# A change to a kernel

A Trainium2 kernel in raw Bass. Each change is traced through the code before it is run; then its result is given, and at the end why.

## The inputs

From the reference program:

~~~python
D_MODEL = 1024
BATCH = 1
SEQ = 512
DEPTH = 2
N_MIXERS = 2
N_RG_LAYERS = (DEPTH + 1) // 2
N_NSA_LAYERS = DEPTH // 2
RMS_EPS = 1e-6
D_FF = 4 * D_MODEL
D_RNN = D_MODEL
RG_BLOCKS = 4
RG_BLOCK_W = D_RNN // RG_BLOCKS
CONV_W = 4
RG_C = 8.0
N_HEADS = 16
HEAD_DIM = D_MODEL // N_HEADS
N_KV_GROUPS = 4
HEADS_PER_GROUP = N_HEADS // N_KV_GROUPS
CMP_LEN = 32
CMP_STRIDE = 16
CMP_RATIO = CMP_LEN // CMP_STRIDE
SLC_LEN = 64
N_SELECT = 16
WINDOW = 512
Q_BLOCK = 128
Q_COLS = N_HEADS * HEAD_DIM
KV_COLS = N_KV_GROUPS * HEAD_DIM
GATE_COLS = 3 * N_HEADS
NSA_IN_COLS = Q_COLS + 6 * KV_COLS + GATE_COLS
ALIBI_MAX = 8.0
NEG_INF = -1e30
FORCE_BONUS = 1e4
CHUNK = 64
D_FF_2 = 2816
NORM_EPS = 1e-6
A_HEADS = 4
A_QK_DIM = 64
A_V_DIM = 2 * A_QK_DIM
A_WIDTH = A_HEADS * A_V_DIM
A_COLS = 3 * A_WIDTH
B_HEAD_DIM = 64
B_WIDTH = D_MODEL - A_WIDTH
B_HEADS = B_WIDTH // B_HEAD_DIM
B_DECAY_RANK = 64
B_A_RANK = 64
B_GATE_RANK = 128
B_VRES_RANK = 32
B_LN_EPS = 64e-5
C_HEADS = 4
def setup_inputs(seed=0):
    out = dict(first_inputs(seed))
    for name, value in second_inputs(seed + 1).items():
        if name != "x":
            out[name + "_2"] = value
    return out
def setup_inputs(seed=0):
    import zlib
    import numpy as np
    out = dict(_drawn_inputs(seed))
    spreads = {}
    factors = {'rg_b_a': 34.253,
     'rg_b_x': 8.0,
     'nsa_b_gate': 8.0,
     'nsa_pe_k': 64.0,
     'nsa_pe_v': 5.154,
     'rwkv_w_up_2': 6.517}
    for name, (base, spread) in spreads.items():
        noise = np.random.default_rng([zlib.crc32(name.encode()), seed]).standard_normal(out[name].shape)
        drawn = base * np.exp(spread * noise) if base else spread * noise
        out[name] = __import__('jax').numpy.asarray(drawn.astype(out[name].dtype))
    for name, factor in factors.items():
        out[name] = (out[name] * factor).astype(out[name].dtype)
    return out
~~~

## The kernel

This version passes the check below. Parts that the changes do not touch are left out, as marked.

~~~python
from contextlib import ExitStack
import math
import concourse.bass as bass
from concourse import mybir
F32 = mybir.dt.float32
F32R = mybir.dt.float32r
ACT = mybir.ActivationFunctionType
ALU = mybir.AluOpType
AX = mybir.AxisListType
P = 128
S = 512
D = 1024
KT = D // P
QT = S // P
CH = 2048
# ... lines 16 to 25 left out
def build(nc, a, out):
    ctx = ExitStack()
    with ctx:
        def sb(name, shape, dt=F32):
            return ctx.enter_context(nc.sbuf_tensor(name, shape, dt))
        def sem(name):
            return ctx.enter_context(nc.semaphore(name))
        x = sb("x", [P, KT, S])
        raw = sb("raw", [P, 2, CH])
        whi = sb("whi", [P, 2, CH], F32R)
        wlo = sb("wlo", [P, 2, CH], F32R)
        split_zone = sb("split_zone", [P, 24 * S])
        zone = nc.sbuf_base - 24 * S * 4
        h_hi = nc.alloc_sbuf_tensor_at("h_hi", [P, KT, S], F32R, offset=zone)
        h_lo = nc.alloc_sbuf_tensor_at("h_lo", [P, KT, S], F32R, offset=zone + 8 * S * 4)
        u_hi = nc.alloc_sbuf_tensor_at("u_hi", [P, 4, S], F32R, offset=zone + 16 * S * 4)
        u_lo = nc.alloc_sbuf_tensor_at("u_lo", [P, 4, S], F32R, offset=zone + 20 * S * 4)
        fsum = sb("fsum", [P, KT, S])
        tmp = sb("tmp", [P, 8, S])
        ident = sb("ident", [P, P])
        ones = sb("ones", [P, P])
        par = sb("par", [P, 3, P])
        eps = sb("eps", [P, 4])
        rstd = sb("rstd", [P, S])
# ... lines 50 to 52 left out
        pbank = [ctx.enter_context(nc.psum_tensor(f"bank{i}", [P, S], F32)) for i in range(8)]
# ... lines 54 to 57 left out
        lo_ready = sem("lo_ready")
        tiles_out = sem("tiles_out")
        done = {k: sem(f"{k}_done") for k in ("pe", "act", "dve", "pool")}
# ... lines 61 to 70 left out
        added = sem("added")
        silu_done = sem("silu_done")
        scaled = sem("scaled")
        f_sq = sem("f_sq")
        f_add = sem("f_add")
        f_sum = sem("f_sum")
        f_root = sem("f_root")
        x_new = sem("x_new")
        f_scaled = sem("f_scaled")
        n_sq = sem("n_sq")
        n_add = sem("n_add")
        n_sum = sem("n_sum")
        n_root = sem("n_root")
# ... lines 84 to 89 stand in the diff
        w_hi, w_lo = sem("w_hi"), sem("w_lo")
        LEFT, RIGHT = slice(0, S // 2), slice(S // 2, S)
        s_pe = sem("s_pe")
        s_act = sem("s_act")
        s_dve = sem("s_dve")
        s_pool = sem("s_pool")
        def at(c, i, k):
            return c if i is None else i * k + c
        def chain(ins):
            act_chain(ins)
# ... lines 100 to 107 left out
        where = {}
# ... lines 109 to 129 left out
        FFN = {}
# ... lines 131 to 140 left out
        PG = dict(mix=0, ffn=16, final=32, conv_w=40, conv_b=72, b_a=80, b_x=88, lam=96)
        PN2, PMU, PSUB, PVEC = 0, 96, 110, 0
        def gain(sec, i):
            return par[:, sec, i:i + 1]
        PLAN = [("setup",), ("norm", None, 0, PG["mix"]), ("rg",), ("norm", None, 0, PG["ffn"]), ("ffn", "f0")]
# ... lines 146 to 148 left out
        owed = ("x", 0, PG["final"], 1.0)
        for l in range(2):
# ... lines 151 to 156 left out
            owed = ("f", 1, n2 + 5 * KT, 0.5)
# ... lines 158 to 210 left out
        before = [0]
        landed = []
        for n, (parts, outs) in enumerate(stream):
            before.append(before[-1] + outs)
            landed.append((landed[n - 2] if n > 1 else 0) + 16 * (1 if parts is None else len(parts)))
        TOTAL = len(stream)
        ffn_base, k = {}, 0
        for step in PLAN:
            if step[0] == "ffn":
                ffn_base[step[1]] = k
# ... lines 221 to 226 stand in the diff
            if stage and (always or (kinds[stage] not in ("norm", "post", "store")
                                     and kinds[stage - 1] != "norm")):
                for k in ("pe", "act", "dve", "pool"):
                    e.wait_ge(done[k], stage)
        def leave(e, k):
            e.drain().then_inc(done[k], 1)
        def load_chunk(e, n, i, dn, dt, src=None):
            parts = stream[n][0] if src is None else [(whole(src.shape[1], src.shape[2]), src)]
            if n >= 2:
                e.wait_ge(lo_ready, at(n - 1, i, dn))
            for dst, s in parts:
                e.dma_start(dst(n % 2), s).then_inc(loaded[n % 2], 16)
        def act_hi(e, n, i=None, dn=0, dt=0):
# ... lines 240 to 242 left out
            if n >= 2:
                e.wait_ge(tiles_out, at(before[n - 1], i, dt))
            e.activation(whi[:, n % 2, :], raw[:, n % 2, :], ACT.Copy).then_inc(hi_ready, 1)
        def dve_lo(e, n, i=None, dn=0, dt=0):
# ... lines 247 to 249 left out
            e.tensor_tensor(wlo[:, n % 2, :], raw[:, n % 2, :], whi[:, n % 2, :].bitcast(F32),
                            ALU.subtract).then_inc(lo_ready, 1)
        def three(pe, o, w_hi, w_lo, r_hi, r_lo, first, last):
            pe.matmul(o, w_hi, r_hi, start=first, stop=False)
            pe.matmul(o, w_hi, r_lo, start=False, stop=False)
            return pe.matmul(o, w_lo, r_hi, start=False, stop=last)
        def pe_chunk(pe, n, kt, mt, hi, lo, outs, free=None, i=None, dn=0, k0=0, first=True, last=True, off=0, ready=True):
            s = n % 2
            if ready:
                pe.wait_ge(lo_ready, at(n + 1, i, dn))
            for m in range(mt):
# ... lines 261 to 266 left out
                ins.then_inc(tiles_out, 1)
        def pe_rows(pe, n, half, outs, free=None, behind=None):
            s = n % 2
            pe.wait_ge(lo_ready, n + 1)
            for t in range(QT):
# ... lines 272 to 280 left out
                ins.then_inc(tiles_out, 1)
                if behind:
                    behind(t)
        def ffn_walk(e, name, gu, dn):
            f = FFN[name]
            G, per = f["groups"], f["gu"] + 1
            n0 = where[name]
# ... lines 288 to 307 left out
        def after_down(name, g):
            gu = FFN[name]["gu"]
            return before[where[name]] + 2 * gu * (g + 2) + 8 * (g + 1)
        def sp_ffn(e, name):
            f = FFN[name]
            def gu(g, n, i, dn, dt):
# ... lines 314 to 318 left out
        def pe_ffn(pe, name, stage):
            f, b, bs = FFN[name], ffn_base[name], swi_base[name]
            def gu(g, n, i, dn, dt):
                half = 4 * (g % 2)
                for c in range(f["gu"]):
                    def free(m):
                        pe.wait_ge(added, at(8 * (b + g) + 2 * c + m - 3, i, 16))
                        if g == 1 and f["swiglu"] and 2 * c + m == 1:
                            pe_sum(pe, stage)
                        if g == 1 and 2 * c + m == 3:
                            pe.wait_ge(n_root, norm_no[stage])
                    if g == 0:
                        if c == 0:
                            pe_first(pe, n, stage, f["swiglu"])
                        continue
                    pe_chunk(pe, n + c, KT, 2, h_hi, h_lo, lambda m: pbank[half + 2 * c + m][:, :], free, i, dn)
            def down(g, n, i, dn, dt):
                half = 4 * (g % 2)
                pe.wait_ge(ulo_done, at(2 * (b + g) + 2, i, 4))
# ... lines 338 to 344 stand in the diff
            def gu(g, n, i, dn, dt):
                if f["swiglu"]:
                    if g > 0:
                        act_hi(e, n + 2, i, dn, dt)
                    for j in range(2):
                        e.wait_ge(gate_done, at(2 * (b + g) + j + 1, i, 4))
                        e.activation(tmp[:, j, :], tmp[:, j, :], ACT.Silu).then_inc(silu_done, 1)
                for j in range(2):
                    u = 2 * (g % 2) + j
                    e.wait_ge(*((prod_done, at(2 * (bs + g) + j + 1, i, 4)) if f["swiglu"] else
                                (gate_done, at(2 * (b + g) + j + 1, i, 4))))
                    if g > 0:
                        e.wait_ge(tiles_out, at(after_down(name, g - 2), i, dt))
                    if f["swiglu"]:
                        e.activation(u_hi[:, u, :], tmp[:, 2 + j, :], ACT.Copy).then_inc(uhi_done, 1)
                    else:
# ... lines 361 to 363 left out
                        e.activation(u_hi[:, u, :], tmp[:, j, :], ACT.Square).then_inc(uhi_done, 1)
                if g > 0 or not f["swiglu"]:
                    act_hi(e, n + f["gu"] + 1, i, dn, dt)
            def down(g, n, i, dn, dt):
                if i is None and g == f["groups"] - 2:
                    e.preload_act_table_set(LOGEXP)
                if i is not None or g < f["groups"] - 1:
                    act_hi(e, n + 2, i, dn, dt)
            if f["swiglu"]:
                e.preload_act_table(ACT.Silu)
            ffn_walk(e, name, gu, down)
        def pool_ffn(e, name):
            b = swi_base[name]
            def gu(g, n, i, dn, dt):
                for j in range(2):
                    e.wait_ge(silu_done, at(2 * (b + g) + j + 1, i, 4))
                    e.tensor_tensor(tmp[:, j, :], tmp[:, j, :], rstd[:, :], ALU.mult).then_inc(scaled, 1)
# ... lines 381 to 386 stand in the diff
            e.wait_ge(n_root, norm_no[stage])
            def gu(g, n, i, dn, dt):
                half = 4 * (g % 2)
                for j in range(2):
                    e.wait_ge(tiles_out, at(before[n] + j + 1, i, dt))
                    if f["swiglu"]:
                        if g > 0:
                            e.wait_ge(prod_done, at(2 * (bs + g - 1) + j + 1, i, 4))
                        ins = e.tensor_tensor(tmp[:, j, :], pbank[half + j][:, :], rstd[:, :], ALU.mult)
# ... lines 396 to 401 left out
                if f["swiglu"]:
                    if g > 0:
                        dve_lo(e, n + 2, i, dn, dt)
                    for j in range(2):
                        e.wait_ge(tiles_out, at(before[n + 1] + j + 1, i, dt))
# ... lines 407 to 409 left out
                        e.tensor_tensor(tmp[:, 2 + j, :], pbank[half + 2 + j][:, :], tmp[:, j, :], ALU.mult)\
                            .then_inc(prod_done, 1)
                for j in range(2):
                    e.wait_ge(uhi_done, at(2 * (b + g) + j + 1, i, 4))
                    u = 2 * (g % 2) + j
                    e.tensor_tensor(u_lo[:, u, :], tmp[:, 2 + j, :], u_hi[:, u, :].bitcast(F32),
                                    ALU.subtract).then_inc(ulo_done, 1)
                if g == 0 and not f["swiglu"]:
                    dve_lo(e, n + f["gu"] + 1, i, dn, dt)
# ... lines 419 to 425 stand in the diff
                    if b + g > 0 or i is not None:
                        e.wait_ge(added, at(8 * (b + g) + m + 1, i, 16))
                    src = pbank[half + m % 4]
                    if f["swiglu"] and g == 0:
                        e.tensor_copy(dst[:, m, :], src[:, :]).then_inc(added, 1)
                    elif final and m == KT - 1 and not early_lo(stage):
                        e.tensor_tensor(dst[:, m, LEFT], dst[:, m, LEFT], src[:, LEFT], ALU.add).then_inc(tail_a, 1)
                        e.tensor_tensor(dst[:, m, RIGHT], dst[:, m, RIGHT], src[:, RIGHT], ALU.add).then_inc(added, 1)
                    else:
                        e.tensor_tensor(dst[:, m, :], dst[:, m, :], src[:, :], ALU.add).then_inc(added, 1)
                    if final and early_lo(stage) and m >= 2:
# ... lines 437 to 442 stand in the diff
        acc = tmp[:, 7, :]
        NSUM, NTOK = pbank[7][:, :], pbank[6][:, 0:QT]
        LOGEXP = "natural_log_exp_and_others"
        TOKENS = ("nsa", "even", "odd")
        def final(e, stage, k):
            kind = PLAN[stage - 1][0]
            if kind == "setup":
                e.wait_ge(added, k + 1)
            elif kind == "ffn":
                name = PLAN[stage - 1][1]
                e.wait_ge(added, 8 * (ffn_base[name] + FFN[name]["groups"]) + k + 1)
            elif kind in ("rg", "nsa", "even"):
                e.wait_ge(out_taken, KT * sum(s_[0] in ("rg", "nsa", "even") for s_ in PLAN[:stage - 1]) + k + 1)
            elif kind == "odd":
                e.wait_ge(od_dve, 20 * 3 + 12 + k + 1)
            else:
                e.wait_ge(x_new, KT * owed_no[stage - 1] + k + 1)
        def owes(stage):
            return PLAN[stage - 1][0] in ("ffn", "rg", "nsa", "even", "odd") and ends[stage - 1] < TOTAL
        def early_lo(stage):
            return PLAN[stage + 1][0] == "norm" and PLAN[stage + 1][1] is None
        WARM = 6
        def owed_bank(stage, part):
            swiglu = PLAN[stage - 1][0] == "ffn" and FFN[PLAN[stage - 1][1]]["swiglu"]
            return pbank[(5 if swiglu else 3) - (part == RIGHT)][:, part]
        def piece(t, n, q):
            return t[:, n % 2, q * 512:q * 512 + 512]
        def act_hi_piece(e, stage, q):
            n = ends[stage - 1] + 1
            e.wait_ge(loaded[n % 2], landed[n])
            e.wait_ge(tiles_out, before[n - 1])
            e.activation(piece(whi, n, q), piece(raw, n, q), ACT.Copy).then_inc(hi_ready if q == 3 else w_hi, 1)
        def dve_lo_piece(e, stage, q):
            n = ends[stage - 1] + 1
            if q == 3:
                e.wait_ge(hi_ready, n + 1)
            else:
                e.wait_ge(w_hi, 3 * owed_no[stage] + q + 1)
            e.tensor_tensor(piece(wlo, n, q), piece(raw, n, q), piece(whi, n, q).bitcast(F32), ALU.subtract)\
                .then_inc(lo_ready if q == 3 else w_lo, 1)
        def square(e, src, k, taken, n, signal):
            if k >= 3:
                e.wait_ge(taken, n + max(1, k - 3))
            e.activation(tmp[:, 4 + k % 3, :], src[:, k, :], ACT.Square).then_inc(signal, 1)
# ... lines 487 to 492 stand in the diff
            for k in range(KT - 1):
                final(e, stage, k)
                square(e, src, k, f_add, 4 * j, f_sq)
            k = KT - 1
            e.wait_ge(f_add, 4 * j + k - 3)
            e.wait_ge(tail_a, j + 1)
            e.activation(tmp[:, 4 + k % 3, LEFT], src[:, k, LEFT], ACT.Square).then_inc(f_sqa, 1)
            final(e, stage, k)
            e.activation(tmp[:, 4 + k % 3, RIGHT], src[:, k, RIGHT], ACT.Square).then_inc(f_sq, 1)
            for i, part in enumerate((LEFT, RIGHT)):
                e.wait_ge(f_sum, 2 * j + i + 1)
                chain(e.activation(rstd[:, part], owed_bank(stage, part), ACT.Ln, bias=eps[:, 0:1], scale=1.0 / D))
                e.activation(rstd[:, part], rstd[:, part], ACT.Exp, scale=-0.5).then_inc(f_root, 1)
# ... lines 506 to 512 stand in the diff
                e.activation(h_hi[:, 0, LEFT], x[:, 0, LEFT], ACT.Copy, scale=gain(sec, g0)).then_inc(n_hi_a, 1)
                act_hi_piece(e, stage, 0)
                for k in range(KT):
                    e.wait_ge(x_new, KT * owed_no[stage] + k + 1)
                    if k == 0:
                        e.activation(h_hi[:, 0, RIGHT], x[:, 0, RIGHT], ACT.Copy, scale=gain(sec, g0)).then_inc(n_hi, 1)
                    else:
                        act_high_tile(e, stage, k)
                    if k in (2, 4, 6):
                        act_hi_piece(e, stage, k // 2)
                    e.activation(fsum[:, k, :], x[:, k, :], ACT.Square).then_inc(n_sq, 1)
# ... lines 524 to 529 left out
            elif kind == "setup":
# ... lines 531 to 539 left out
                for k in range(KT):
                    e.activation(fsum[:, k, :], x[:, k, :], ACT.Square).then_inc(n_sq, 1)
            else:
# ... lines 543 to 547 left out
                e.wait_ge(tiles_out, before[ends[stage - 1]])
# ... lines 549 to 566 left out
            ins = e.activation(rstd[:, :], rstd[:, :], ACT.Exp, scale=-0.5)
            if token:
                ins = e.activation(rstat[:, QT:2 * QT], rstat[:, 0:QT], ACT.Exp, scale=-0.5)
            ins.then_inc(n_root, 1)
            if token:
                e.wait_ge(n_root, j + 1)
            if root_first and kind != "setup":
                act_hi(e, ends[stage - 1] + 3)
        def walks_two(stage):
# ... lines 576 to 581 stand in the diff
                    e.wait_ge(f_add, 4 * j + k - 1)
                e.tensor_tensor(acc, tmp[:, 4, :] if k == 1 else acc, tmp[:, 4 + k % 3, :], ALU.add).then_inc(f_add, 1)
        def pool_norm(e, stage):
            j = norm_no[stage]
            if PLAN[stage][1] is not None:
                pool_owed(e, stage)
                e.wait_ge(n_add, 7 * j + 7)
                return
            if PLAN[stage - 1][0] == "setup":
                for k in range(1, 4):
                    e.wait_ge(n_sq, k + 1)
                    if k > 1:
                        e.wait_ge(n_add, k - 1)
                    e.tensor_tensor(acc, fsum[:, 0, :] if k == 1 else acc, fsum[:, k, :], ALU.add)\
                        .then_inc(n_add, 5 if k == 3 else 1)
                return
            for k in range(1, KT):
                e.wait_ge(n_sq, KT * j + k + 1)
# ... lines 600 to 606 stand in the diff
                pe.wait_ge(f_sq, KT * j + 6)
                pe.matmul(out, ones[:, :], tmp[:, 6, part], start=True, stop=False)
                pe.wait_ge(f_sq, KT * j + 7)
                pe.matmul(out, ones[:, :], tmp[:, 4, part], start=False, stop=False)
                pe.wait_ge(f_add, 4 * j + 4)
                pe.matmul(out, ones[:, :], acc[:, part], start=False, stop=False)
                if part == LEFT:
                    pe.wait_ge(f_sqa, j + 1)
                else:
                    pe.wait_ge(f_sq, KT * j + 8)
                pe.matmul(out, ones[:, :], tmp[:, 5, part], start=False, stop=True).then_inc(f_sum, 1)
            if PLAN[stage][0] == "norm":
                n = ends[stage - 1]
                pe.wait_ge(lo_ready, n + 1)
                for r in range(WARM):
                    pe.matmul(pbank[6][:, :], whi[:, n % 2, 0:P], whi[:, n % 2, 0:S], start=True, stop=True)
        def pe_sum(pe, stage):
            j = norm_no[stage - 1]
            pe.wait_ge(n_add, 7 * j + 7)
            if PLAN[stage - 2][0] == "setup":
                pe.matmul(NSUM, ones[:, :], acc, start=True, stop=False)
                for k in range(4, KT):
                    pe.wait_ge(n_sq, k + 1)
# ... lines 630 to 635 left out
            pe.matmul(NSUM, ones[:, :], acc, start=True, stop=True).then_inc(n_sum, 1)
        def lo_tile(e, stage, k):
            sec, g0 = PLAN[stage][2:4]
            e.wait_ge(n_hi, KT * norm_no[stage] + k + 1)
            e.scalar_tensor_tensor(h_lo[:, k, :], x[:, k, :], gain(sec, g0 + k), h_hi[:, k, :].bitcast(F32),
                                   ALU.mult, ALU.subtract).then_inc(n_lo, 1)
        def dve_owed_tile(e, stage, k, chain, then=None):
            kind, sec, g0, scale = PLAN[stage][1]
            if kind == "x":
                e.scalar_tensor_tensor(x[:, k, :], x[:, k, :], gain(sec, g0 + k), rstd[:, :], ALU.mult, ALU.mult)\
                    .then_inc(x_new, 1)
                if then:
                    then()
                return
            e.scalar_tensor_tensor(tmp[:, k % 4, :], fsum[:, k, :], gain(sec, g0 + k), rstd[:, :],
                                   ALU.mult, ALU.mult).then_inc(f_scaled, 1)
            if then:
                then()
            e.wait_ge(f_scaled, KT * (owed_no[stage] - 1) + k + 1)
            e.scalar_tensor_tensor(x[:, k, :], tmp[:, k % 4, :], scale, x[:, k, :], ALU.mult, ALU.add)\
                .then_inc(x_new, 1)
        def dve_owed_first(e, stage):
            kind, sec, g0, scale = PLAN[stage][1]
            j, f = owed_no[stage], kind == "f"
            nsec, n0 = PLAN[stage][2:4]
            def scaled_part(part):
                if f:
                    e.scalar_tensor_tensor(tmp[:, 0, part], fsum[:, 0, part], gain(sec, g0), rstd[:, part],
                                           ALU.mult, ALU.mult).then_inc(f_scaled_a if part == LEFT else f_scaled, 1)
            def new_part(part):
                done = x_new_a if part == LEFT else x_new
                if f:
                    e.wait_ge(*((f_scaled_a, j) if part == LEFT else (f_scaled, KT * (j - 1) + 1)))
                    e.scalar_tensor_tensor(x[:, 0, part], tmp[:, 0, part], scale, x[:, 0, part], ALU.mult, ALU.add)\
                        .then_inc(done, 1)
                else:
                    e.scalar_tensor_tensor(x[:, 0, part], x[:, 0, part], gain(sec, g0), rstd[:, part], ALU.mult,
                                           ALU.mult).then_inc(done, 1)
            def low_part(part):
                e.wait_ge(*((n_hi_a, j + 1) if part == LEFT else (n_hi, KT * norm_no[stage] + 1)))
                e.scalar_tensor_tensor(h_lo[:, 0, part], x[:, 0, part], gain(nsec, n0), h_hi[:, 0, part].bitcast(F32),
                                       ALU.mult, ALU.subtract).then_inc(n_lo_a if part == LEFT else n_lo, 1)
            e.wait_ge(f_root, 2 * j + 1)
            scaled_part(LEFT)
            new_part(LEFT)
            e.wait_ge(f_root, 2 * j + 2)
            scaled_part(RIGHT)
            if f:
                low_part(LEFT)
            new_part(RIGHT)
            if not f:
# ... lines 687 to 697 stand in the diff
                dve_lo_piece(e, stage, 3)
                j = norm_no[stage]
                for k in range(1, KT):
                    e.wait_ge(n_sq, KT * j + k + 1)
                    if k > 1:
                        e.wait_ge(n_add, 7 * j + k - 1)
                    e.tensor_tensor(acc, fsum[:, 0, :] if k == 1 else acc, fsum[:, k, :], ALU.add).then_inc(n_add, 1)
# ... lines 705 to 708 left out
            else:
# ... lines 710 to 718 left out
                for k in range(6 if PLAN[stage - 1][0] == "ffn" else 4, KT):
                    lo_tile(e, stage, k)
                dve_lo(e, ends[stage - 1] + 1)
            if walks_two(stage):
                for c in (2, 3):
                    dve_lo(e, ends[stage - 1] + c)
        def dve_post(e, stage, chain):
            e.wait_ge(f_root, 2 * owed_no[stage] + 2)
            for k in range(KT):
                dve_owed_tile(e, stage, k, chain)
        def pe_first(pe, n, stage, both=True):
# ... lines 730 to 741 stand in the diff
                    w = k * 256 + m * P
                    ins = three(pe, pbank[2 * c + m][:, cut], whi[:, s, w:w + P], wlo[:, s, w:w + P], h_hi[:, k, cut],
                                h_lo[:, k, cut], k == 0 and cut != RIGHT, k == KT - 1)
                    if k == KT - 1:
                        ins.then_inc(tiles_out, 1)
            if PLAN[stage - 2][0] == "setup":
                for k in range(KT):
# ... lines 749 to 755 left out
            if PLAN[stage - 1][1] is None:
                for k in range(KT):
                    part(0, k)
                    if k == 4 and not both:
                        pe_sum(pe, stage)
                if both:
                    for k in range(KT):
                        part(1, k)
# ... lines 764 to 776 stand in the diff
                part(1, k)
        xrows = fsum[:, :, :].rearrange("p t n -> p (t n)").rearrange("p (q c) -> p q c", q=QT)
        prow = arena[:, 0:S].rearrange("p (r n) -> p r n", n=P)
        def vec(v, n):
            return v.rearrange("(r n) -> r n", n=P) if n == 1 else v.rearrange("l (r n) -> (l r) n", n=P)
        ROWS = [(0, PG["mix"], vec(a["norm_mix"], 2)), (0, PG["ffn"], vec(a["norm_ffn"], 2)),
                (0, PG["final"], vec(a["norm_final"], 1)), (0, PG["conv_w"], vec(a["rg_conv_w"][0], 2)),
# ... lines 784 to 803 left out
        def pe_setup(pe):
# ... lines 805 to 811 left out
            pe.wait_ge(const_in, 16 * sum(r == 0 for r, _, _ in ROWS))
            pe.wait_ge(added, 1)
            pe.transpose(pbank[0][:, 0:P], prow[:, 0, :], ident[:, :]).then_inc(setup_par, 1)
            pe.wait_ge(const2_in, 16 * sum(r > 0 for r, _, _ in ROWS))
            pe.wait_ge(added, 4)
# ... lines 817 to 825 left out
        def take_x(e, k):
            e.wait_ge(setup_pe, k + 1)
            src, dst = pbank[k][:, :], x[:, k, :]
            ins = e.tensor_copy(dst, src) if k < 4 else e.activation(dst, src, ACT.Copy)
            ins.then_inc(added, 1)
# ... lines 831 to 843 left out
        def take_store(e, half, q, signal):
            e.wait_ge(store_pe, 4 * half + q + 1)
            dst = orows[:, q, half * 512:half * 512 + 512]
            src = pbank[STORE_BANKS[half][q]][:, :]
            ins = e.activation(dst, src, ACT.Copy) if signal is store_act else e.tensor_copy(dst, src)
            ins.then_inc(signal, 1)
# ... lines 850 to 855 left out
        def sp_store(e, stage):
            for half in range(2):
                for q in range(QT):
                    if half == 1 and q % 2:
                        e.wait_ge(store_dve, q // 2 + 1)
                    else:
                        e.wait_ge(store_act, 4 + q // 2 + 1 if half else q + 1)
# ... lines 863 to 878 left out
        def dve_out(e, name, add, stage=None):
            n = where[name]
            for m in range(KT):
                e.wait_ge(tiles_out, before[n] + m + 1)
# ... lines 883 to 920 left out
        def pe_rg(pe, stage):
            n0 = where["rg_in"]
# ... lines 923 to 943 left out
            for c in range(4):
                def free(m):
                    pe.wait_ge(rg_sig, 8 + 2 * c + m + 1)
# ... lines 947 to 960 left out
        def act_rg(e, chain):
# ... lines 962 to 968 left out
            def gates(i):
                g, b = RG_EV[i]
                for m in range(2):
                    t = 2 * b + m
                    gate_tile_done(e, i, m)
                    e.activation((RR, GI)[g][:, t, :], pbank[2 * (i % 4) + m][:, :], ACT.Sigmoid,
                                 bias=gain(0, PG[("b_a", "b_x")[g]] + t)).then_inc(rg_sig, 1)
# ... lines 976 to 980 left out
            def tap(t):
                e.wait_ge(rg_ev, t + 1)
                e.activation(XB[:, t, :], PX[:, t % 2, 0:S], ACT.Identity, scale=gain(0, PG["conv_w"] + t),
                             bias=gain(0, PG["conv_b"] + t)).then_inc(rg_tap, 1)
            n0 = where["rg_in"]
# ... lines 986 to 1053 left out
        def dve_rg(e, stage, chain):
            n0, ng, ny = where["rg_in"], where["rg_gates"], where["rg_y"]
# ... lines 1056 to 1311 left out
        def pe_nsa(pe, stage):
# ... lines 1313 to 1337 left out
            n0 = where["nsa_in"]
            t = 0
            for c in range(10):
                def free(m):
                    if t + m >= 8:
                        pe.wait_ge(na_ev, t + m - 7)
                    if c == 7:
                        pe.wait_ge(*((na_gate, 1) if m == 0 else (na_act, 4)))
# ... lines 1346 to 1466 left out
        def act_nsa(e, chain):
            n0 = where["nsa_in"]
# ... lines 1469 to 1472 left out
            def exps(n, q):
                w = slice(Q_AT[q], Q_AT[q] + (q + 1) * P)
                for hd in range(2):
                    s_ = prob[n % 2][hd][:, w]
# ... lines 1477 to 1556 left out
        def dve_nsa(e, stage, chain):
            n0 = where["nsa_in"]
            dst = [zc[:, j, :] for j in range(4)] + [qT[:, j, :] for j in range(8)] + [ksT[:, 0, :], ksT[:, 1, :],
# ... lines 1560 to 1776 left out
        def pe_even(pe, stage):
            n0 = where["even_a"]
            t = 0
            for c in range(6):
                def free(m):
                    if t + m >= 8:
                        pe.wait_ge(ev_q, t + m - 7)
                    if c == 2 and m == 1:
                        pe_sum(pe, stage)
# ... lines 1786 to 1876 left out
        def act_even(e, chain):
            n0 = where["even_a"]
# ... lines 1879 to 1889 left out
            def exps(u):
                nk = (u % QT + 1) * P
                e.wait_ge(dsc_dve, u + 1)
                for m in range(2):
                    s_ = prob_d(u, m)[:, 0:nk]
# ... lines 1895 to 1957 left out
        def dve_even(e, stage, chain):
            n0 = where["even_a"]
# ... lines 1960 to 1967 left out
            dst = [qa[:, j, :] for j in range(4)] + [ka[:, j, :] for j in range(4)]
# ... lines 1969 to 2457 left out
        def do_fr(e, ins, name, p, chain=True):
# ... lines 2459 to 2461 left out
        def do_bk(e, ins, name, p, chain=True):
# ... lines 2463 to 2500 left out
        def dve_tok(e, p, name):
            src, dst, b = (("t_al", tokA, 0), ("t_v", tokV, 4))[name == "tokV"]
# ... lines 2503 to 2936 left out
~~~

## The check

Each version is built for the chip and then run in the instruction-level simulator with its race detector on. The run must end, and the outputs must be finite and agree with the reference within bounds. A version can fail by a data race, a semaphore race, a deadlock, NaN or inf, wrong values, a read of memory that it has not written, or a refusal by the build. The simulator fills memory that was never written with NaN and refuses most reads of bytes that still belong to an earlier tile. The race detector takes semaphore waits and drains, with what follows from them, as order. Queue order serves between TensorE's matmuls and transposes, except in the row-tile case below; on another engine it does not order a compute instruction's write after an earlier compute instruction's read, whatever the distance. It also counts as data races, when nothing orders them, two engines on one PSUM bank and 32-partition quadrant, reads included; two matmuls from different row tiles of one tiling mode into one bank and quadrant; and two Pool instructions in which different Q7 cores both read or both write the same 16 partitions, the cores being counted from each operand's start partition. A wait on an engine's compute instruction covers its earlier compute instructions. Most reads of SBUF or PSUM bytes last written under another tensor's name are refused, padding included.

## Change 1, to the kernel above

~~~diff
--- before.py
+++ after.py
@@ -84,6 +84,8 @@
         n_hi = sem("n_hi")
         n_lo = sem("n_lo")
         tail_a = sem("tail_a")
+        half_out, half_added, half_sq, half_sum = sem("half_out"), sem("half_added"), sem("half_sq"), sem("half_sum")
+        x_new_b, f_scaled_b, n_hi_b, n_lo_b = sem("x_new_b"), sem("f_scaled_b"), sem("n_hi_b"), sem("n_lo_b")
         f_sqa = sem("f_sqa")
         f_scaled_a, x_new_a = sem("f_scaled_a"), sem("x_new_a")
         n_hi_a, n_lo_a = sem("n_hi_a"), sem("n_lo_a")
@@ -221,6 +223,9 @@
                 k += FFN[step[1]]["groups"]
         norm_no = {i: sum(s_[0] == "norm" for s_ in PLAN[:i]) for i in range(len(PLAN))}
         owed_no = {i: sum(s_[0] in ("norm", "post") and s_[1] is not None for s_ in PLAN[:i]) for i in range(len(PLAN))}
+        def halves(stage):
+            return PLAN[stage][0] == "norm" and PLAN[stage][1] is not None and PLAN[stage - 1][0] == "ffn"
+        halves_no = {i: sum(halves(s_) for s_ in range(1, i)) for i in range(len(PLAN))}
         swi_base = {n_: b_ - sum(FFN[m_]["groups"] for m_ in FFN if not FFN[m_]["swiglu"]) for n_, b_ in ffn_base.items()}
         def enter(e, stage, always=False):
             kinds = [s_[0] for s_ in PLAN]
@@ -338,7 +343,27 @@
                 def free(m):
                     if m > 3:
                         pe.wait_ge(added, at(8 * (b + g) + m + 5, i, 16))
+                if i is None and g == f["groups"] - 1 and halves(stage + 1):
+                    down_halves(n, half, 2 * (g % 2), free)
+                    return
                 pe_chunk(pe, n, 2, 8, u_hi, u_lo, lambda m: pbank[half + m % 4][:, :], free, i, dn, k0=2 * (g % 2))
+            def down_halves(n, half, k0, free):
+                pe.wait_ge(lo_ready, n + 1)
+                def tile(m, cut):
+                    for k in range(2):
+                        c = k * KT * P + m * P
+                        ins = three(pe, pbank[half + m % 4][:, cut], whi[:, n % 2, c:c + P], wlo[:, n % 2, c:c + P],
+                                    u_hi[:, k0 + k, cut], u_lo[:, k0 + k, cut], k == 0 and cut != RIGHT, k == 1)
+                    return ins
+                for m in range(4):
+                    tile(m, slice(0, S)).then_inc(tiles_out, 1)
+                for m in range(4, 8):
+                    free(m)
+                    tile(m, LEFT).then_inc(half_out, 1)
+                for m in range(4, 8):
+                    tile(m, RIGHT).then_inc(tiles_out, 1)
+                    if m == 4:
+                        pe_half_sum(pe, stage + 1, LEFT)
             ffn_walk(pe, name, gu, down)
         def act_ffn(e, name):
             f, b, bs = FFN[name], ffn_base[name], swi_base[name]
@@ -381,6 +406,14 @@
             def down(g, n, i, dn, dt):
                 pass
             ffn_walk(e, name, gu, down)
+        def late_right(e, stage, m):
+            name = PLAN[stage][1]
+            f, g = FFN[name], FFN[name]["groups"] - 1
+            n = where[name] + f["gu"] * (g + 1) + g
+            e.wait_ge(tiles_out, before[n] + m + 1)
+            e.wait_ge(added, 8 * (ffn_base[name] + g) + m + 1)
+            e.tensor_tensor(f["dst"][:, m, RIGHT], f["dst"][:, m, RIGHT], pbank[4 * (g % 2) + m - 4][:, RIGHT], ALU.add)\
+                .then_inc(added, 1)
         def dve_ffn(e, name, stage):
             f, b, bs = FFN[name], ffn_base[name], swi_base[name]
             dst = f["dst"]
@@ -419,7 +452,8 @@
             def down(g, n, i, dn, dt):
                 final = i is None and g == f["groups"] - 1
                 half = 4 * (g % 2)
-                for m in range(8):
+                by_halves = final and halves(stage + 1)
+                for m in range(4 if by_halves else 8):
                     if m == 4 and not final:
                         dve_lo(e, n + 1, i, dn, dt)
                     e.wait_ge(tiles_out, at(before[n] + m + 1, i, dt))
@@ -437,6 +471,15 @@
                         lo_tile(e, stage + 1, m - 2)
                     if final and not early_lo(stage) and m == 1:
                         dve_lo(e, n + 1)
+                if by_halves:
+                    hj = halves_no[stage + 1]
+                    for m in range(4, 8):
+                        e.wait_ge(half_out, 4 * hj + m - 3)
+                        e.wait_ge(added, 8 * (b + g) + m + 1)
+                        e.tensor_tensor(dst[:, m, LEFT], dst[:, m, LEFT], pbank[half + m - 4][:, LEFT], ALU.add)\
+                            .then_inc(tail_a if m == 7 else half_added, 1)
+                    late_right(e, stage, 4)
+                    late_right(e, stage, 5)
                 if not final and (i is not None or g < f["groups"] - 2 or early_lo(stage)):
                     dve_lo(e, n + 2, i, dn, dt)
             ffn_walk(e, name, gu, down)
@@ -487,6 +530,48 @@
         def act_high_tile(e, stage, k):
             sec, g0 = PLAN[stage][2:4]
             e.activation(h_hi[:, k, :], x[:, k, :], ACT.Copy, scale=gain(sec, g0 + k)).then_inc(n_hi, 1)
+        def act_root(e, stage, chain, i, part):
+            e.wait_ge(f_sum, 2 * owed_no[stage] + i + 1)
+            chain(e.activation(rstd[:, part], owed_bank(stage, part), ACT.Ln, bias=eps[:, 0:1], scale=1.0 / D))
+            e.activation(rstd[:, part], rstd[:, part], ACT.Exp, scale=-0.5).then_inc(f_root, 1)
+        def act_halves(e, stage, chain):
+            src = x if PLAN[stage][1][0] == "x" else fsum
+            j, hj = owed_no[stage], halves_no[stage]
+            sec, g0 = PLAN[stage][2:4]
+            def right(k):
+                final(e, stage, k)
+                e.activation(tmp[:, 3 if k == 7 else k, RIGHT], src[:, k, RIGHT], ACT.Square).then_inc(f_sq, 1)
+            def high(k, part, signal):
+                e.activation(h_hi[:, k, part], x[:, k, part], ACT.Copy, scale=gain(sec, g0 + k)).then_inc(signal, 1)
+            for k in range(4):
+                final(e, stage, k)
+                e.activation(tmp[:, k, :], src[:, k, :], ACT.Square).then_inc(f_sq, 1)
+            for k in range(4, 7):
+                e.wait_ge(half_added, 3 * hj + k - 3)
+                e.activation(tmp[:, k, LEFT], src[:, k, LEFT], ACT.Square).then_inc(half_sq, 1)
+            e.wait_ge(f_add, 4 * j + 3)
+            e.wait_ge(tail_a, j + 1)
+            e.activation(tmp[:, 3, LEFT], src[:, 7, LEFT], ACT.Square).then_inc(f_sqa, 1)
+            right(4)
+            right(5)
+            act_root(e, stage, chain, 0, LEFT)
+            right(6)
+            e.wait_ge(x_new_a, j + 1)
+            high(0, LEFT, n_hi_a)
+            right(7)
+            act_hi_piece(e, stage, 0)
+            e.wait_ge(x_new_b, hj + 1)
+            high(1, LEFT, n_hi_b)
+            act_root(e, stage, chain, 1, RIGHT)
+            for k in range(KT):
+                e.wait_ge(x_new, KT * j + k + 1)
+                if k < 2:
+                    high(k, RIGHT, n_hi)
+                else:
+                    act_high_tile(e, stage, k)
+                if k in (2, 4, 6):
+                    act_hi_piece(e, stage, k // 2)
+                e.activation(fsum[:, k, :], x[:, k, :], ACT.Square).then_inc(n_sq, 1)
         def act_owed(e, stage, chain):
             src = x if PLAN[stage][1][0] == "x" else fsum
             j = owed_no[stage]
@@ -506,7 +591,9 @@
         def act_norm(e, stage, chain):
             j = norm_no[stage]
             kind = PLAN[stage - 1][0]
-            if PLAN[stage][1] is not None:
+            if halves(stage):
+                act_halves(e, stage, chain)
+            elif PLAN[stage][1] is not None:
                 act_owed(e, stage, chain)
                 sec, g0 = PLAN[stage][2:4]
                 e.wait_ge(x_new_a, owed_no[stage] + 1)
@@ -576,6 +663,25 @@
             return PLAN[stage + 1][0] != "ffn" or FFN[PLAN[stage + 1][1]]["swiglu"]
         def pool_owed(e, stage):
             j = owed_no[stage]
+            if halves(stage):
+                hj = halves_no[stage]
+                for k in range(1, 4):
+                    e.wait_ge(f_sq, KT * j + k + 1)
+                    if k > 1:
+                        e.wait_ge(f_add, 4 * j + k - 1)
+                    e.tensor_tensor(acc, tmp[:, 0, :] if k == 1 else acc, tmp[:, k, :], ALU.add).then_inc(f_add, 1)
+                e.wait_ge(f_add, 4 * j + 3)
+                e.wait_ge(half_sq, 3 * hj + 1)
+                e.tensor_tensor(acc[:, LEFT], acc[:, LEFT], tmp[:, 4, LEFT], ALU.add).then_inc(half_sum, 1)
+                e.wait_ge(half_sq, 3 * hj + 2)
+                e.wait_ge(half_sum, 3 * hj + 1)
+                e.tensor_tensor(acc[:, LEFT], acc[:, LEFT], tmp[:, 5, LEFT], ALU.add).then_inc(half_sum, 1)
+                e.wait_ge(f_sq, KT * j + 5)
+                e.tensor_tensor(acc[:, RIGHT], acc[:, RIGHT], tmp[:, 4, RIGHT], ALU.add).then_inc(half_sum, 1)
+                e.wait_ge(f_sq, KT * j + 6)
+                e.wait_ge(half_sum, 3 * hj + 3)
+                e.tensor_tensor(acc[:, RIGHT], acc[:, RIGHT], tmp[:, 5, RIGHT], ALU.add).then_inc(f_add, 1)
+                return
             for k in range(1, 5):
                 e.wait_ge(f_sq, KT * j + k + 1)
                 if k > 1:
@@ -600,7 +706,28 @@
                 if k > 1:
                     e.wait_ge(n_add, 7 * j + k - 1)
                 e.tensor_tensor(acc, tmp[:, 4, :] if k == 1 else acc, tmp[:, 4 + k % 3, :], ALU.add).then_inc(n_add, 1)
+        def pe_half_sum(pe, stage, part):
+            j, hj = owed_no[stage], halves_no[stage]
+            out = owed_bank(stage, part)
+            if part == LEFT:
+                pe.wait_ge(half_sq, 3 * hj + 3)
+            else:
+                pe.wait_ge(f_sq, KT * j + 7)
+            pe.matmul(out, ones[:, :], tmp[:, 6, part], start=True, stop=False)
+            if part == LEFT:
+                pe.wait_ge(half_sum, 3 * hj + 2)
+            else:
+                pe.wait_ge(f_add, 4 * j + 4)
+            pe.matmul(out, ones[:, :], acc[:, part], start=False, stop=False)
+            if part == LEFT:
+                pe.wait_ge(f_sqa, j + 1)
+            else:
+                pe.wait_ge(f_sq, KT * j + 8)
+            pe.matmul(out, ones[:, :], tmp[:, 3, part], start=False, stop=True).then_inc(f_sum, 1)
         def pe_owed(pe, stage):
+            if halves(stage):
+                pe_half_sum(pe, stage, RIGHT)
+                return
             j = owed_no[stage]
             for part in (LEFT, RIGHT):
                 out = owed_bank(stage, part)
@@ -687,11 +814,54 @@
                 low_part(LEFT)
             dve_lo_piece(e, stage, 0)
             return lambda: low_part(RIGHT)
+        def dve_halves_first(e, stage):
+            kind, sec, g0, scale = PLAN[stage][1]
+            j, hj, f = owed_no[stage], halves_no[stage], kind == "f"
+            nsec, n0 = PLAN[stage][2:4]
+            def scaled_part(k, part):
+                if f:
+                    e.scalar_tensor_tensor(tmp[:, k, part], fsum[:, k, part], gain(sec, g0 + k), rstd[:, part],
+                                           ALU.mult, ALU.mult)\
+                        .then_inc((f_scaled_b if k else f_scaled_a) if part == LEFT else f_scaled, 1)
+            def new_part(k, part):
+                done = (x_new_b if k else x_new_a) if part == LEFT else x_new
+                if f:
+                    e.wait_ge(*(((f_scaled_b, hj) if k else (f_scaled_a, j)) if part == LEFT
+                                else (f_scaled, KT * (j - 1) + k + 1)))
+                    e.scalar_tensor_tensor(x[:, k, part], tmp[:, k, part], scale, x[:, k, part], ALU.mult, ALU.add)\
+                        .then_inc(done, 1)
+                else:
+                    e.scalar_tensor_tensor(x[:, k, part], x[:, k, part], gain(sec, g0 + k), rstd[:, part], ALU.mult,
+                                           ALU.mult).then_inc(done, 1)
+            def low_part(k, part):
+                e.wait_ge(*(((n_hi_b, hj + 1) if k else (n_hi_a, j + 1)) if part == LEFT
+                            else (n_hi, KT * norm_no[stage] + k + 1)))
+                e.scalar_tensor_tensor(h_lo[:, k, part], x[:, k, part], gain(nsec, n0 + k),
+                                       h_hi[:, k, part].bitcast(F32), ALU.mult, ALU.subtract)\
+                    .then_inc((n_lo_b if k else n_lo_a) if part == LEFT else n_lo, 1)
+            e.wait_ge(f_root, 2 * j + 1)
+            scaled_part(0, LEFT)
+            new_part(0, LEFT)
+            late_right(e, stage - 1, 6)
+            late_right(e, stage - 1, 7)
+            low_part(0, LEFT)
+            scaled_part(1, LEFT)
+            new_part(1, LEFT)
+            dve_lo_piece(e, stage, 0)
+            low_part(1, LEFT)
+            e.wait_ge(f_root, 2 * j + 2)
+            scaled_part(0, RIGHT)
+            new_part(0, RIGHT)
+            scaled_part(1, RIGHT)
+            low_part(0, RIGHT)
+            new_part(1, RIGHT)
+            return lambda: low_part(1, RIGHT)
         def dve_norm(e, stage, chain):
             if PLAN[stage][1] is not None:
-                first_low = dve_owed_first(e, stage)
-                for k in range(1, KT):
-                    dve_owed_tile(e, stage, k, chain, (lambda: lo_tile(e, stage, k - 1)) if k > 1 else first_low)
+                k0 = 2 if halves(stage) else 1
+                first_low = dve_halves_first(e, stage) if halves(stage) else dve_owed_first(e, stage)
+                for k in range(k0, KT):
+                    dve_owed_tile(e, stage, k, chain, (lambda: lo_tile(e, stage, k - 1)) if k > k0 else first_low)
                     if k in (3, 5):
                         dve_lo_piece(e, stage, k // 2)
                 lo_tile(e, stage, KT - 1)
@@ -730,12 +900,12 @@
             owed = PLAN[stage - 1][1] is not None
             def part(c, k, cut=slice(0, S)):
                 s = (n + c) % 2
-                if c == 1 and owed and k % 2 == 0:
+                if c == 1 and owed and k % 2 == 0 and cut != RIGHT:
                     pe.wait_ge(*((lo_ready, n + 2) if k == 6 else (w_lo, 3 * owed_no[stage - 1] + k // 2 + 1)))
                 elif k == 0 and not (c == 1 and owed):
                     pe.wait_ge(lo_ready, n + c + 1)
                 if cut == LEFT:
-                    pe.wait_ge(n_lo_a, owed_no[stage - 1] + 1)
+                    pe.wait_ge(*((n_lo_b, halves_no[stage - 1] + 1) if k else (n_lo_a, owed_no[stage - 1] + 1)))
                 elif c == 0:
                     pe.wait_ge(n_lo, KT * norm_no[stage - 1] + k + 1)
                 for m in range(2):
@@ -764,13 +934,22 @@
                         if k == 3:
                             pe_sum(pe, stage)
                 return
-            part(0, 0, LEFT)
-            part(0, 0, RIGHT)
-            part(1, 0)
-            for k in range(1, 6):
+            if halves(stage - 1):
+                for cut in (LEFT, RIGHT):
+                    for k in range(2):
+                        for c in range(2):
+                            part(c, k, cut)
+                part(0, 2)
+            else:
+                part(0, 0, LEFT)
+                part(0, 0, RIGHT)
+                part(1, 0)
+                part(0, 1)
+                part(0, 2)
+                part(1, 1)
+            for k in range(3, 6):
                 part(0, k)
-                if k > 1:
-                    part(1, k - 1)
+                part(1, k - 1)
             part(0, 6)
             part(0, 7)
             for k in range(5, KT):
~~~

### Trace

1. Hunks, in order.
- New semaphores: half_out, half_added, half_sq, half_sum, x_new_b, f_scaled_b, n_hi_b, n_lo_b.
- `halves(stage)` and `halves_no`: owed norms directly after an ffn, with their index.
- pe_ffn `down`: on the last group, `down_halves` replaces `pe_chunk`. It touches banks half..half+3, tiles_out, half_out and the owed bank.
- `late_right`: a DVE add of the RIGHT half of tile m, incrementing added.
- dve_ffn `down`: tiles 0-3 whole, LEFT of 4-7 (half_added, tail_a), then RIGHT of 4 and 5.
- act_root and act_halves: squares into tmp 0-6 and 3, rstd, h_hi, fsum. act_norm dispatches to them.
- pool_owed: sums in acc, full width and then by half.
- pe_half_sum: LEFT inside the ffn, RIGHT in pe_owed.
- dve_halves_first: tiles 0 and 1 by halves. dve_norm starts its loop at k0=2.
- pe_first: tiles 0 and 1 by halves, for both chunks.

2. Is the new path reached? PLAN's middle lines are left out. However, `owed = ("x", 0, PG["final"], 1.0)` and `owed_bank`'s test `PLAN[stage - 1][0] == "ffn"` show an owed norm after an ffn, and the old branch `final and m == KT - 1 and not early_lo(stage)` served the same place. The path is in use; take hj=0 for its first instance.

3. Counts of added. Setup gives 8, so before group g the count is 8(b+g)+8. `free(m)` waits for 8(b+g)+m+5: m=4 waits for 8(b+g)+9, the add of this group's tile 0, which last read bank half+0. m=7 waits for 8(b+g)+12, the add of tile 3. In late_right, m=4 waits for 8(base+g)+5 and m=7 for +8, both from the previous group. `final` for k=7 asks 8(base+groups)+8, which late_right(7) supplies. These agree.

4. Are the half-wide accumulations right? The LEFT tile's first matmul has `k == 0 and cut != RIGHT` true, so start=True clears the whole bank's bits. The RIGHT tile's first matmul has start=False and finds clear bits, so it overwrites. The Trainium skill's PSUM page says the zero region is the whole 2 KiB bank, and that a matmul without the flag overwrites where the bit is clear. Between LEFT and RIGHT of m=4, the other matmuls go to half+1..half+3. The values are right.

5. Who else is on a bank while RIGHT is written? PE order on the last group:
- `tile(m, LEFT).then_inc(half_out, 1)` for m=4,5,6,7, raising half_out to 1,2,3,4;
- `tile(4, RIGHT)`, into bank half+0, tiles_out before[n]+5;
- pe_half_sum LEFT;
- tile 5, 6 and 7 RIGHT.

DVE, for m=4: `e.wait_ge(half_out, 4 * hj + m - 3)`, that is 1, then it reads `pbank[half + m - 4][:, LEFT]`, bank half+0, and increments half_added to 1.
Does any PE wait before tile(4, RIGHT) depend on that read? down_halves opens with lo_ready, then free(4)..free(7). The latest is free(7), added 8(b+g)+12, from tile 3's add. That add stands before the m=4 LEFT read in DVE order, so it says nothing about the read. No wait lies between tile(7, LEFT) and tile(4, RIGHT).

6. The other direction: is the DVE read held until after tile(4, RIGHT)? Its waits are half_out 1 and added 8(b+g)+5. half_out 1 comes from tile(4, LEFT). The first DVE wait covering RIGHT is tiles_out before[n]+5 in late_right(4), which comes after all four LEFT reads. So a PE write to columns 256-511 of bank half+0 and a DVE read of columns 0-255 of that bank, on all four quadrants, are ordered neither way. The columns are disjoint, but the PSUM page gives the collision per bank and quadrant, and the check counts that pair as a race.

7. Do tiles 5-7 have the same hole? pe_half_sum LEFT comes before them and waits for half_sq 3, half_sum 2 and f_sqa j+1. ACT raises f_sqa after `e.wait_ge(tail_a, j + 1)`, which DVE raises on the m=7 LEFT read. PE therefore writes banks half+1, half+2 and half+3 RIGHT after those reads. Only m=4, placed before the sum by `if m == 4`, is uncovered. Likewise tile(5, LEFT) is on another bank than the m=4 read, so LEFT writes do not meet it.

8. Does the PE half sum deadlock? It needs f_sqa, hence tail_a, hence DVE's four LEFT adds, whose waits are half_out 1..4, already issued. DVE then waits at late_right(4) on tiles_out before[n]+5, raised before the sum. late_right(5) waits for +6, after the sum. ACT's right(4) and right(5) follow the LEFT squares; act_root LEFT gives f_root 2j+1, which releases new_part(0, LEFT) and late_right(6) and (7), on which ACT's right(6) and right(7) depend. ACT waits for x_new_a before right(7), and DVE raises that before late_right(6). No cycle.

9. tmp and acc reuse. ACT rewrites tmp[:, 3, LEFT] after f_add 4j+3, when Pool has read tile 3. tmp[:, 3, RIGHT] in right(7) comes later on the same engine, behind the same wait. Pool's four RIGHT and LEFT adds each wait on half_sum or f_add for their predecessor; the first RIGHT add needs only the full-width f_add 3, already waited. The f_add total is 4, as `4 * j` expects. DVE writes tmp 0 LEFT after f_root, which descends from Pool's reads. PE's sum reads tmp 6, acc and tmp 3 with waits on each.

10. Owed banks. The last half is 0 for 11 groups or 4 for 16 groups, if a group covers 256 rows as the two u tiles suggest, while owed_bank gives 5 and 4 or 3 and 2. The sums miss the down banks. Their earlier readers belong to the group before, and the added waits of free cover those.

11. pe_first: for c=1, the LEFT cut at k=0 waits for w_lo piece 0, which DVE raises before low_part(1, LEFT). The RIGHT cuts wait for n_lo k+1: low_part(0, RIGHT) gives 1, and the returned lambda gives 2 after tile 2's scaling. f_scaled counts are 1 for tile 0 and 2 for tile 1 against `KT * (j - 1) + k + 1`. Consistent.

12. Weighing. Shapes, counts and values hold, and no cycle appears. The one fault is PE's RIGHT tile 4 into bank half+0 beside DVE's LEFT read of that bank. Nothing orders the two on any schedule, so a detector working from waits should report it when the first such ffn ends, before any output is compared. The expected outcome is a data race by PSUM bank conflict. The remaining doubt is whether DVE's short read always ending during tile(7, LEFT) could hide it.

Verdict before the run: it fails with a data race (chance of passing: 8 in 100).

### Result

The version failed with a data race.

~~~text
PsumBankConflict: PSUM bank conflict (core 0): PE WRITE(bank4) and the earlier DVE READ(bank4) both use PSUM bank 4, partitions 0-31, and nothing orders them: the earlier instruction is DVE instruction #1101 and engine PE is only synchronized with DVE instructions through #1100.
Prior Instruction I-6737 : DVE TensorTensor wait:S[added]>=253 out=[dt.float32@x_set+2048:[[4096, 128], [1, 256]]] in=[dt.float32@x_set+2048:[[4096, 128], [1, 256]], dt.float32@bank4_set:[[512, 128], [1, 256]]] op=AluOpType.add  update:S[half_added]++1
Current Instruction I-14492 :  PE Matmult out=[dt.float32@bank4_set+256:[[512, 128], [1, 256]]] in=[dt.float32r@u_hi_51_set+1280:[[2048, 128], [1, 256]], dt.float32r@whi_set+2560:[[4096, 128], [1, 128]]] start_tensor_calc=False stop_tensor_calc=False tile_size=(128, 128) tile_position=(0, 0) 
~~~

## Trying a fix

Steps 5 and 6 found it: added 253 and `half_added` mark DVE's tile-4 LEFT read, `bank4_set+256` PE's tile-4 RIGHT write. PE needs that `half_added` count. Likewise `pe_first`'s early chunk-1 LEFT matmuls can meet ACT's RIGHT `Ln` read in bank 2; the sum moves to bank 4.

~~~diff
--- before.py
+++ after.py
@@ -362,4 +362,6 @@
                     tile(m, LEFT).then_inc(half_out, 1)
                 for m in range(4, 8):
+                    if m == 4:
+                        pe.wait_ge(half_added, 3 * halves_no[stage + 1] + 1)
                     tile(m, RIGHT).then_inc(tiles_out, 1)
                     if m == 4:
@@ -508,4 +510,6 @@
         def owed_bank(stage, part):
             swiglu = PLAN[stage - 1][0] == "ffn" and FFN[PLAN[stage - 1][1]]["swiglu"]
+            if halves(stage) and part == RIGHT:
+                return pbank[4][:, part]
             return pbank[(5 if swiglu else 3) - (part == RIGHT)][:, part]
         def piece(t, n, q):
~~~

The tile-4 LEFT add gives the first of three `half_added` increments and needs only `half_out` 1, already issued, so the wait closes the race without a cycle. The RIGHT sum's wait on `f_sq` 7 descends from `late_right` of tile 6, after bank 4's last DVE read, and `pe_first` leaves bank 4 alone. The remaining risk is left-out code, where another user of bank 4 or a skipped branch could show a further fault. Chance of passing: 77 in 100.

The patched version stopped with an error in the simulator.

~~~text
RuntimeError: I-14493: start=False matmul into bank4 outside an open accumulation group in that PSUM bank (none started, already stopped, or the data belongs to another group): missing start=True?
~~~

### A second try, on top of the first

The bank race is gone; a second fault that it hid now shows. I-14493, likely the racing matmul shifted by the added wait, is a `start=False` matmul into bank4. In `down_halves`, `three` receives `k == 0 and cut != RIGHT` and `k == 1`. `tile(4, LEFT)` therefore starts a group and stops it at its second row tile. `tile(4, RIGHT)` then begins with `start=False`, with no group open in that bank; step 4 judged only the clear bits. `pe_first` differs: its stop is `k == KT - 1`, so its group stays open across both cuts. A repair must give each half of a down tile its own start. That is safe here because DVE has read each LEFT half before its RIGHT matmul, and a start clears bits, not data. Leaving LEFT unstopped would put DVE's read inside an open group.

~~~diff
--- before.py
+++ after.py
@@ -354,5 +354,5 @@
                         c = k * KT * P + m * P
                         ins = three(pe, pbank[half + m % 4][:, cut], whi[:, n % 2, c:c + P], wlo[:, n % 2, c:c + P],
-                                    u_hi[:, k0 + k, cut], u_lo[:, k0 + k, cut], k == 0 and cut != RIGHT, k == 1)
+                                    u_hi[:, k0 + k, cut], u_lo[:, k0 + k, cut], k == 0, k == 1)
                     return ins
                 for m in range(4):
~~~

Every down tile, whole or by halves, now opens its group at `k == 0` and closes it at `k == 1`, so the same error cannot recur in tiles 5 to 7. RIGHT's start clears the bank's bits after LEFT is finished and read, and only RIGHT is read later. No count changes. What remains is a fault later on the path, in the sums, in `pe_first` or in left-out lines, none of which the run has reached. Chance of passing: 77 in 100.

The patched version passed the check.

The run confirms that the patched version builds and passes in the simulator; it was not run on a chip. The `half_added` wait cures the race and gives up the overlap of DVE's first LEFT add with `tile(4, RIGHT)`. The bank 4 hunk was not tested alone and guesses at PLAN's left-out lines. "needs only `half_out` 1" omits the add's `added` wait. "must give each half" is too strong, at least on the chip: the Trainium skill's PSUM page allows a synchronised read mid-group. The second try's hunk only meets the simulator's group rule: by the bits of step 4, the first RIGHT matmul overwrites on the chip with or without its own start.

## Why change 1 failed

The deciding rule is the checker's, and the Trainium skill's PSUM page agrees: two engines collide per bank and 32-partition quadrant, disjoint columns included. Before the change the last group's tiles went through `pe_chunk`, and DVE read each tile, tile 7 in two halves, only behind its `tiles_out` count; no later write of the same tile went into a bank under that read.

On a chip, overlap would raise `PSUM_COLLISION` and could corrupt DVE's read, so this is real harm whenever the timing meets.

The second fault has a rule of its own, which is the simulator's group rule: a matmul with `start=False` that this rule covers needs a group still open in its bank. Step 4's reading of the cleared bits holds for the chip, but it did not ask whether the group was open.

For bank 2, `part(0, 0, RIGHT)` and its `n_lo` wait formerly stood before the first chunk-1 matmul. Whether PLAN puts such an owed norm, with `pe_first` after it, behind a non-SwiGLU FFN is not printed.

The trace in hindsight. Steps 5 and 6 decided it, and the bank in the message settles half = 4. Step 7's cover for tiles 5 to 7 through `tail_a` holds.

Step 12 is false in "The one fault is PE's RIGHT tile 4": the second run refused the `start=False` that step 4 had accepted from the bits alone. Where a non-SwiGLU case feeds `pe_first`, bank 2 would also be written beside ACT's RIGHT `Ln` read; no run showed that. Step 10 looked only at earlier readers of the owed banks and missed that later reuse.

Step 2 leaned on the unprinted PLAN lines and step 10 on assumed group counts. The patched version ran to the end, which supports step 8.

To carry over. When a tile is split by columns within one PSUM bank so that another engine reads one half early, check that waits order that read and TensorE's write of the other half, and, for the simulator's group rule, that the half read early has been stopped and that the other half's first matmul meets the rule, as here by starting a group. Check too who reads a borrowed bank when matmuls are moved ahead of the wait that used to cover it.
